# A change to a kernel

A Trainium2 kernel in raw Bass. Each change is traced through the code before it is run; then its result is given, and at the end why.

## The inputs

From the reference program:

~~~python
D_MODEL = 2048
BATCH = 1
SEQ = 512
DEPTH = 1
MEM_LEN = 256
HEAD_DIM = 128
N_CONV_GROUPS = 4
CONV_W = N_CONV_GROUPS * HEAD_DIM
CONV_K = 31
N_FOX_HEADS = 8
FOX_W = N_FOX_HEADS * HEAD_DIM
N_MEM_HEADS = 4
MEM_W = N_MEM_HEADS * HEAD_DIM
MIX_W = CONV_W + FOX_W + MEM_W
Q_BLOCK = 128
EPS = 1e-6
FORGET_BIAS_INIT = 2.0
SPLITS = (
    CONV_W,
    2 * CONV_W,
    3 * CONV_W,
    3 * CONV_W + FOX_W,
    3 * CONV_W + 2 * FOX_W,
    3 * CONV_W + 3 * FOX_W,
    3 * CONV_W + 3 * FOX_W + N_FOX_HEADS,
    3 * CONV_W + 4 * FOX_W + N_FOX_HEADS,
    3 * CONV_W + 4 * FOX_W + N_FOX_HEADS + MEM_W,
)
D_IN = 3 * CONV_W + 4 * FOX_W + N_FOX_HEADS + 2 * MEM_W
CHUNK = 64
MIX_WIDTH = D_MODEL
ATT_WIDTH = MIX_WIDTH // 2
HG_WIDTH = MIX_WIDTH - ATT_WIDTH
ATT_HEAD_DIM = 128
ATT_HEADS = ATT_WIDTH // ATT_HEAD_DIM
ATT_LEFT_CHUNKS = 8
ATT_BAND = ATT_LEFT_CHUNKS + 1
MAX_REL = 128
HG_EXPAND = 128
HG_HEADS = HG_WIDTH // HG_EXPAND
HG_KDIM = HG_EXPAND
def setup_inputs(seed=0):
    out = dict(first_inputs(seed))
    for name, value in second_inputs(seed + 1).items():
        if name != "x":
            out[name + "_2"] = value
    return out
def setup_inputs(seed=0):
    import zlib
    import numpy as np
    out = dict(_drawn_inputs(seed))
    spreads = {}
    factors = {'norm_g': 2.717,
     'mem_norm_g': 8.0,
     'b_f': 52.144,
     'conv_b': 7.751,
     'conv_ln_g': 5.496,
     'conv_ln_b': 8.0,
     'b_ada_2': 5.746,
     'q_norm_g_2': 8.0,
     'k_norm_g_2': 8.0,
     'rel_bias_2': 2.972,
     'lower_bounds_2': 2.842}
    for name, (base, spread) in spreads.items():
        noise = np.random.default_rng([zlib.crc32(name.encode()), seed]).standard_normal(out[name].shape)
        drawn = base * np.exp(spread * noise) if base else spread * noise
        out[name] = __import__('jax').numpy.asarray(drawn.astype(out[name].dtype))
    for name, factor in factors.items():
        out[name] = (out[name] * factor).astype(out[name].dtype)
    return out
~~~

## The kernel

This version passes the check below. Parts that the changes do not touch are left out, as marked.

~~~python
from contextlib import ExitStack
import concourse.bass as bass
from concourse import mybir
ALU = mybir.AluOpType
ACT = mybir.ActivationFunctionType
AX_X = mybir.AxisListType.X
F32 = mybir.dt.float32
F32R = mybir.dt.float32r
BF16 = mybir.dt.bfloat16
U16 = mybir.dt.uint16
P = 128
D = 2048
KT = D // P
S = 512
# ... lines 15 to 27 left out
NATT = 8
# ... lines 29 to 57 left out
TILE0 = {}
_t = 0
for _name, (_n, _w) in PHASES.items():
    TILE0[_name] = _t
# ... lines 62 to 75 left out
        self.sem, self.base, self.per = sem, {}, {}
# ... lines 77 to 84 left out
        self.eng, self.sem, self.n = eng, sem, 0
    def step(self, ins):
        self.n += 1
        ins.then_inc(self.sem, 1)
    def settle(self):
        if self.n:
            self.eng.wait_ge(self.sem, self.n)
# ... lines 92 to 97 left out
def build(nc, wt, ada, bias, xT, memT, pw, cols_d, consts_d, starts_d, masks_d, spill, c_row, cum_rows, out):
    ctx = ExitStack()
    with ctx:
        def sb(name, shape, dt=F32, stack=ctx):
            return stack.enter_context(nc.sbuf_tensor(name, shape, dt))
        def sem(name):
            return ctx.enter_context(nc.semaphore(name))
        act_hi = sb("act_hi", [P, KT, S], F32R)
        act_lo = sb("act_lo", [P, KT, S], F32R)
# ... lines 107 to 109 left out
        Y = sb("Y", [P, KT, S])
        raw = sb("raw", [P, 2, D])
        w_hi = sb("w_hi", [P, 2, D], F32R)
        w_lo = sb("w_lo", [P, 2, D], F32R)
# ... lines 114 to 118 left out
        mod = sb("mod", [P, 48])
# ... lines 120 to 122 left out
        gall = sb("gall", [P, KT])
# ... lines 124 to 127 left out
        ssq_a = sb("ssq_a", [P, S])
        ssq_b = sb("ssq_b", [P, S])
        r1 = sb("r1", [P, S])
        wk = sb("wk", [P, 4, S])
        ones_r = sb("ones_r", [P, P], F32R)
        ones, ident = consts[:, 0:P], consts[:, P:2 * P]
# ... lines 134 to 140 stand in the diff
        hP = mkv[:, 0, 0, :].rearrange("p (t n) -> p t n", t=2)
        hbk = mkv[:, 0, 2:4, :].rearrange("p a m -> p (a m)")
        with ExitStack() as early:
# ... lines 144 to 152 left out
        c_all = sb("c_all", [P, D], F32, first)
        cT = ssq_a
# ... lines 155 to 196 left out
        s_raw = [sem("s_raw0"), sem("s_raw1")]
# ... lines 198 to 202 left out
        w_hi_done = sem("w_hi_done")
        w_split = sem("w_split")
        proj_done = sem("proj_done")
        evac = [sem("evac0"), sem("evac1")]
        mem_split = sem("mem_split")
        moving = sem("moving")
        moving_hi = sem("moving_hi")
# ... lines 210 to 254 left out
        squares_ready = Count(sem("squares_ready"), out1=4)
        squares_added = Count(sem("squares_added"), out1=2)
        residual_tile = Count(sem("residual_tile"), out1=2)
# ... lines 258 to 273 left out
        scores_masked = Count(sem("scores_masked"), hg=1)
        kv_full = Count(sem("kv_full"), hg=2)
# ... lines 276 to 285 stand in the diff
                probsT_ready, value_ready, heads_full, heads_done, gate_in, gate_soft, gate_log, gate_sig,
                side_full, side_free, side_in, ln_ready, ln_soft, ln_log, ln_sig, pw_in, pw_full,
# ... lines 288 to 305 left out
        def tile_no(phase, i, j):
            return PHASES[phase][1] * i + (TILE0[phase] + j)
        def half(phase, i, j):
            return PHASES[phase][1] // 2 * i + (TILE0[phase] + j) // 2
        def slot(phase, j):
            return (TILE0[phase] + j) % 2
        def loop(eng, phase, body, peel=0, head=0, order=None):
            n = PHASES[phase][0]
            def once(i):
                if order is not None:
                    order.again()
                body(i)
                if order is not None:
                    order.settle()
            if order is not None:
                order.settle()
            for i in range(head):
                once(i)
            if n - peel - head > 1:
                with eng.Fori(head, n - peel) as i:
                    once(i)
            else:
                peel = n - head
            for i in range(n - peel, n):
                once(i)
        block = ctx.enter_context(nc.Block())
        @block.sync
        def _(sp):
            sp.dma_start(cols[:, :], cols_d).then_inc(s_cols, 16)
            for k in range(4):
                c = slice(k * S, (k + 1) * S)
                sp.dma_start(raw[:, 0, c], wt[0][:, c]).then_inc(s_first[k], 16)
                sp.dma_start(Y[:, k, :], xT[:, k, :]).then_inc(s_early[k], 16)
            sp.dma_start(raw[:, 1, :], wt[1]).then_inc(s_raw[1], 16)
            sp.dma_start(Y[:, 4:8, :], xT[:, 4:8, :]).then_inc(s_x[1], 16)
            sp.wait_ge(s_credits, 1)
            def load(phase, i, j, ahead=3):
# ... lines 343 to 345 left out
                sp.wait_ge(w_split, t + ahead)
                s = (TILE0[phase] + j + ahead) % 2
                sp.dma_start(raw[:, s, :], wt[t + ahead]).then_inc(s_raw[s], 16)
            load("quad", 0, 0, 2)
            for g in (2, 3):
                sp.dma_start(Y[:, 4 * g:4 * g + 4, :], xT[:, 4 * g:4 * g + 4, :]).then_inc(s_x[g], 16)
# ... lines 352 to 364 left out
            def ada_piece(g, slot):
# ... lines 366 to 369 left out
                sp.dma_start(ada_ring[:, slot, :], ada[g]).then_inc(s_ada[slot], 16)
# ... lines 371 to 387 left out
            def out1(i):
                for j in range(2):
                    load("out1", i, j)
                    ada_ahead("out1", i, j)
                    sp.wait_ge(residual_tile.sem, residual_tile.at("out1", i, j + 1))
                    sp.dma_start(spill[2 * i + j], Y[:, 2 * i + j, :]).then_inc(s_store[j], 16)
# ... lines 394 to 396 left out
            def att(i):
                sp.wait_ge(bias_used.sem, bias_used.at("att", i, 0))
                sp.dma_start(bt[:, :], bias[i]).then_inc(s_bias, 16)
# ... lines 400 to 404 left out
            loop(sp, "hg", lambda i: [load("hg", i, j) for j in range(4)])
# ... lines 406 to 410 left out
            def out2(i):
                for j in range(2):
# ... lines 413 to 415 left out
                    if not (isinstance(i, int) and i == 7):
                        sp.dma_start(stage2[:, j, :], spill[2 * i + (2 + j)]).then_inc(s_stage[j], 16)
            loop(sp, "out2", out2, peel=2)
            for j in range(2):
                sp.wait_ge(s_store[j], 16 * 16)
# ... lines 421 to 437 stand in the diff
                    mm(o, wh, lo[:, k, 0:n], start=False, stop=False)
                    last = mm(o, wl, hi[:, k, 0:n], start=False, stop=at == KT - 1)
                    if at == KT - 1:
                        last.then_inc(proj_done, 1)
                    elif used is not None:
                        last.then_inc(used, 1)
                    if hooks and at in hooks:
                        hooks[at]()
# ... lines 446 to 467 left out
            def quad():
                banks = (ps_s[:, 0, :], ps_s[:, 1, :], ps_t[:, 0, :], ps_t[:, 1, :])
                for k in range(KT):
# ... lines 471 to 473 left out
                    elif n == 0:
                        pe.wait_ge(w_split, TILE0["quad"] + g + 2)
                    pe.wait_ge(moving, 1 + k + 1)
                    if k == KT - 1:
                        side("xnorm", 0, 0, x_sum)
                    for m in range(4):
# ... lines 480 to 484 left out
                        if n == 3 and m == 3:
                            last.then_inc(proj_done, 1)
# ... lines 487 to 501 left out
            def scores(phase, i, t, q, k):
                pe.wait_ge(qk_ready.sem, qk_ready.at(phase, i, 1))
                pe.wait_ge(scores_free.sem, scores_free.at(phase, i, max(t - 1, 0)))
                w = P * (t + 1)
                mm(ps_s[:, t % 2, 0:w], q[:, t * P:(t + 1) * P], k[:, 0:w], start=True, stop=True,
                   skip_group_check=True).then_inc(scores_full.sem, 1)
# ... lines 508 to 578 left out
            project("gate", 0, 0, hooks={7: channel_sum(0)})
            project("gate", 0, 1, hooks={3: channel_sum(1)})
            project("gate", 0, 2)
            project("gate", 0, 3, used=x_used)
# ... lines 583 to 588 left out
                        last = mm(bank, pwt[:, c, m * P:(m + 1) * P], qkv[:, c, :], start=c == 0, stop=c == NCONV - 1)
                    last.then_inc(pw_full.sem, 1)
            late = [*range(4, KT), *range(4)]
# ... lines 592 to 599 stand in the diff
                mm(ps_x[:, :], ones, ssq_a[:, :], start=True, stop=False)
                pe.wait_ge(squares_ready.sem, squares_ready.at("out1", 7, 3))
                mm(ps_o[:, :], ones, wk[:, 3, :], start=False, stop=True).then_inc(norm2_sum, 1)
# ... lines 603 to 611 stand in the diff
                steps += [(j, k) for j in range(2) for k in range(LEAD, KT)]
# ... lines 613 to 619 stand in the diff
                    last = mm(ps_p[:, s, :], wl, act_hi[:, k, :], start=False, stop=k == KT - 1)
                    if k == KT - 1:
                        last.then_inc(proj_done, 1)
            def att(i):
                q, k, v = qkv2[:, 0, :], qkv2[:, 1, :], qkv2[:, 2, :]
                def square_sum(j):
# ... lines 626 to 632 stand in the diff
                    sums, scored = {4: lambda: square_sum(1)}, (10, 11, 14)
# ... lines 634 to 640 stand in the diff
                                            13: lambda: turn_probs("att", i, 1, tp2[:, 0, :]),
                                            14: lambda: turn_probs("att", i, 2, tp2[:, 0, :]),
                                            15: lambda: turn_probs("att", i, 3, tp2[:, 0, :])})
                weigh("att", i, 3, qkv2[:, 3, :], tp2[:, 1, :])
            loop(pe, "att", att, head=1)
            def hg(i):
# ... lines 647 to 700 left out
                project("hg", i, 3, hooks={0: level(4), 2: level(5), 4: level(6), 6: level(7),
                                           7: lambda: turn_value("hg", i, 1, hvT[:, :], QT),
                                           9: chunk_states, 10: turn_pairs, 13: within, 15: across},
                        used=h_used if isinstance(i, int) and i == 7 else None)
# ... lines 705 to 713 left out
        def _(act):
# ... lines 715 to 717 left out
            def split(phase, i, j, ahead=1):
                t = tile_no(phase, i, j) + ahead
                if isinstance(t, int) and t >= NTILES:
                    return
                s = (TILE0[phase] + j + ahead) % 2
                act.wait_ge(s_raw[s], 16 * (half(phase, i, j + ahead) + 1))
                act.wait_ge(proj_done, t if not isinstance(t, int) else max(t, 1))
                fn(w_hi[:, s, :], raw[:, s, :], ACT.Copy).then_inc(w_hi_done, 1)
# ... lines 726 to 738 left out
            def sigmoid(phase, i, j, k, src, dst):
                if src is None:
                    act.wait_ge(proj_done, tile_no(phase, i, j) + 2)
# ... lines 742 to 749 left out
            def x_hi(g):
                for k in range(4 * g, 4 * g + 4):
                    if g == 0:
                        act.wait_ge(s_first[k], 16)
                        c = slice(k * S, (k + 1) * S)
                        fn(w_hi[:, 0, c], raw[:, 0, c], ACT.Copy).then_inc(first_hi, 1)
# ... lines 756 to 758 left out
                    fn(act_hi[:, k, :], Y[:, k, :], ACT.Identity, scale=col("norm_g", k)).then_inc(moving_hi, 1)
            def x_squares(g):
                for k in range(4 * g, 4 * g + 4):
                    if k >= 2:
                        act.wait_ge(sq_y if k % 2 else sq_x, k // 2)
                    fn(wk[:, k % 2, :], Y[:, k, :], ACT.Square).then_inc(sqs, 1)
            def mem_highs(g):
                act.wait_ge(s_mem[g], 16)
                for k in range(4 * g, 4 * g + 4):
                    fn(mem_hi[:, k, :], mem_raw[:, k, :], ACT.Identity, scale=col("mem_norm_g", k)).then_inc(mem_high, 1)
# ... lines 769 to 803 left out
            rows(mem_norm, ps_x[:, 0:MEM], D, mem_total).then_inc(side_free.sem, 1)
# ... lines 805 to 813 left out
            def mem(i):
# ... lines 815 to 818 left out
                fn(mkv[:, 1, i, :], ps_x[:, 0:MEM], ACT.Copy).then_inc(side_free.sem, 1)
            loop(act, "mem", mem, head=1)
            act.wait_ge(proj_done, tile_no("mem", 3, 1) + 2)
            act.wait_ge(s_cum_rows, 16)
            act.dma_start(Y[:, 4:4 + NFOX, :], cum_rows.unsqueeze(0).broadcast_to([P, NFOX, S])).then_inc(s_cum_all, 16)
            act.wait_ge(s_c_row, 16)
            act.dma_start(c_all[:, :], c_row.rearrange("p k -> (p k)").unsqueeze(0).broadcast_to([P, D])).then_inc(
# ... lines 826 to 829 left out
            def memh(i):
# ... lines 831 to 833 left out
                fn(qkv[:, 3, 0:MEM], mkv[:, 1, i, :], ACT.Copy).then_inc(value_ready.sem, 1)
                act.wait_ge(max_ready.sem, max_ready.at("memh", i, 1))
                for t in range(QT):
                    e = fn(tp[:, 0, t * MEM:(t + 1) * MEM], ps_s[:, t // 2, t % 2 * MEM:(t % 2 + 1) * MEM], ACT.Exp,
                           bias=stat[:, 1, t:t + 1], accum_out=stat[:, 2, t:t + 1])
# ... lines 839 to 842 left out
                fn(stat[:, 4, 0:1], one_c, ACT.Copy).then_inc(exp_done.sem, 1)
                for j in range(MT):
                    act.wait_ge(probsT_full.sem, probsT_full.at("memh", i, j + 1))
                    fn(tp[:, 1, j * S:(j + 1) * S], ps_t[:, j, :], ACT.Copy).then_inc(probsT_ready.sem, 1)
# ... lines 847 to 853 left out
            fn(cn[:, :, :].rearrange("p t h -> p (t h)"), ps_x[:, 0:QT * NFOX], ACT.Copy).then_inc(side_free.sem, 1)
            def exps(phase, i, t, pr):
                act.wait_ge(max_ready.sem, max_ready.at(phase, i, t + 1))
                e = pr[:, CAUSAL[t]:CAUSAL[t] + P * (t + 1)]
                fn(e, e, ACT.Exp, bias=stat[:, 1, t:t + 1], accum_out=stat[:, 2, t:t + 1]).then_inc(exp_done.sem, 1)
            def probsT(phase, i, j, pt):
# ... lines 860 to 862 left out
                fn(pt[:, CAUSAL_T[j]:CAUSAL_T[j] + n], ps_t[:, j % 2, 0:n], ACT.Identity, scale=scale).then_inc(
                    probsT_ready.sem, 1)
            def value_out(phase, i, j, dst):
                act.wait_ge(proj_done, tile_no(phase, i, j) + 2)
                o.step(fn(dst, ps_p[:, slot(phase, j), :], ACT.Copy))
                o.settle()
                act.sem_inc(evac[slot(phase, j)], 1)
                act.sem_inc(value_ready.sem, 1)
            def value_turned(phase, i, k, dst):
                act.wait_ge(side_full.sem, side_full.at(phase, i, k))
                fn(dst, ps_x[:, :], ACT.Copy).then_inc(side_free.sem, 1)
# ... lines 874 to 892 left out
            for c in range(NCONV):
                fn(qkv[:, c, :], Y[:, c, :], ACT.Square).then_inc(ln_squares, 1)
# ... lines 895 to 898 left out
            def ln_silu(channels):
                for c in (*channels, channels[-1] + 1):
                    if c <= channels[-1]:
                        softplus(qkv[:, c, :], Y[:, c, :]).then_inc(ln_soft.sem, 1)
# ... lines 903 to 911 left out
            def y_hi(order_):
                for k in order_:
                    fn(act_hi[:, k, :], Y[:, k, :], ACT.Copy).then_inc(moving_hi, 1)
            act.wait_ge(heads_done.sem, heads_done.at("fox", 7, 1))
            for k in range(4, KT):
                if k == 10:
                    conv_gate(2)
                act.wait_ge(x_used, k + 1) if k < KT - 1 else act.wait_ge(proj_done, tile_no("out1", 0, 0) + 1)
                y_hi([k])
            conv_gate(3)
            split("out1", 0, 0)
# ... lines 923 to 925 left out
            def squares(i, j):
                act.wait_ge(residual_tile.sem, residual_tile.at("out1", i, j + 1))
                act.wait_ge(squares_added.sem, squares_added.at("out1", i, j))
                y, s = Y[:, 2 * i + j, :], j % 2
# ... lines 930 to 932 left out
            def out1(i):
                if not (isinstance(i, int) and i == 0):
                    split("out1", i, 0)
# ... lines 936 to 947 stand in the diff
            o.step(fn(wk[:, 2, :], ps_o[:, :], ACT.Ln, scale=1.0 / D, bias=col("eps_square")))
            o.settle()
            fn(wk[:, 2, :], wk[:, 2, :], ACT.Exp, scale=-0.5).then_inc(norm2_rows.sem, 1)
            for k in range(KT):
                if k == 2:
                    act.wait_ge(side_full.sem, side_full.at("norm2", 0, 1))
                    o.step(fn(r1[:, :], ps_x[:, :], ACT.Ln, scale=1.0 / D, bias=eps_c))
                    o.settle()
# ... lines 956 to 968 stand in the diff
                    if j == 0:
                        act.wait_ge(heads_done.sem, heads_done.at("att", i, 0))
                    src = ps_p[:, slot("att", j), :]
                    if isinstance(i, int) and j == 0:
                        src = qkv2[:, 0, :]
                        o.step(fn(src, ps_p[:, slot("att", j), :], ACT.Copy))
                        o.settle()
                        act.sem_inc(evac[slot("att", j)], 1)
                    o.step(fn(wk[:, 0, :], src, ACT.Square))
                    o.settle()
                    fn(sq2_hi[:, :], wk[:, 0, :], ACT.Copy).then_inc(squares_hi.sem, 1)
                def norm_rows(j):
                    act.wait_ge(side_full.sem, side_full.at("att", i, j + 1))
                    o.step(fn(wk[:, 1, :], ps_x[:, :], ACT.Ln, scale=1.0 / P, bias=eps_c))
                    o.settle()
# ... lines 984 to 990 stand in the diff
                    norm(0)
                    split("att", i, 1)
# ... lines 993 to 997 left out
                    exps("att", i, t, tp2[:, 0, :])
                value_out("att", i, 2, qkv2[:, 2, :])
                split("att", i, 3)
                exps("att", i, 3, tp2[:, 0, :])
# ... lines 1002 to 1006 left out
            def hg(i):
                split("hg", i, 0)
                act.wait_ge(proj_done, tile_no("hg", i, 0) + 2)
                softplus(wk[:, 1, :], ps_p[:, slot("hg", 0), :]).then_inc(gate_soft.sem, 1)
# ... lines 1011 to 1017 left out
                fn(hd[:, 0, :], wk[:, 0, :], ACT.Ln, scale=hcol[:, 1, bass.ds(i, 1)],
                   bias=hcol[:, 2, bass.ds(i, 1)]).then_inc(forget_log.sem, 1)
# ... lines 1020 to 1037 left out
                fn(hkn[:, :, :].rearrange("p t d -> p (t d)"), ps_x[:, :], ACT.Copy).then_inc(side_free.sem, 1)
# ... lines 1039 to 1044 left out
                if isinstance(i, int):
                    for k in range(KT - 1):
                        act.wait_ge(h_used, k + 1)
                        fn(act_hi[:, k, :], Y[:, k, :], ACT.Copy).then_inc(moving_hi, 1)
# ... lines 1049 to 1051 left out
                fn(sq3_hi[:, :], wk[:, 0, :], ACT.Copy).then_inc(squares_hi.sem, 1)
                if isinstance(i, int):
                    act.wait_ge(proj_done, tile_no("hg", i, 3) + 2)
                    softplus(wk[:, 2, :], ps_p[:, slot("hg", 3), :]).then_inc(gate_soft.sem, 1)
# ... lines 1056 to 1061 left out
                fn(ssq_a[:, :], ssq_a[:, :], ACT.Exp, scale=-0.5).then_inc(rms_rows.sem, 1)
# ... lines 1063 to 1066 left out
            act.wait_ge(proj_done, tile_no("out2", 0, 0) + 1)
            act.wait_ge(heads_done.sem, heads_done.at("hg", 7, 1))
            fn(act_hi[:, KT - 1, :], Y[:, KT - 1, :], ACT.Copy).then_inc(moving_hi, 1)
            def out2(i):
                if not (isinstance(i, int) and i == 0):
                    split("out2", i, 0)
                split("out2", i, 1)
            loop(act, "out2", out2, peel=1, head=1)
        @block.vector
        def _(dve):
            o = Order(dve, own["dve"])
            tt, ts, stt = dve.tensor_tensor, dve.tensor_scalar, dve.scalar_tensor_tensor
# ... lines 1079 to 1081 left out
            def split(phase, i, j, ahead=1):
                t = tile_no(phase, i, j) + ahead
                if isinstance(t, int) and t >= NTILES:
                    return
# ... lines 1086 to 1099 stand in the diff
                dve.wait_ge(gate_sig.sem, gate_sig.at(phase, i, k))
            dve.wait_ge(s_credits, 1)
            dve.wait_ge(s_cols, 16)
            def x_lo(g):
                for k in range(4 * g, 4 * g + 4):
                    if g == 0:
                        dve.wait_ge(first_hi, k + 1)
                        c = slice(k * S, (k + 1) * S)
                        last = tt(w_lo[:, 0, c], raw[:, 0, c], w_hi[:, 0, c].bitcast(F32), ALU.subtract)
                        last.then_inc(first_split, 1)
                    dve.wait_ge(moving_hi, 1 + k + 1)
                    stt(act_lo[:, k, :], Y[:, k, :], col("norm_g", k), act_hi[:, k, :].bitcast(F32), ALU.mult,
                        ALU.subtract).then_inc(moving, 1)
                if g == 0:
                    dve.wait_ge(first_split, 4)
                    dve.sem_inc(w_split, 1)
                    dve.sem_inc(w_hi_done, 1)
# ... lines 1117 to 1129 left out
            def log_sigmoid_z(phase, i, k, z, dst):
                dve.wait_ge(gate_soft.sem, gate_soft.at(phase, i, k))
                stt(dst, z, 0.0, dst, ALU.min, ALU.subtract).then_inc(gate_log.sem, 1)
                dve.wait_ge(gate_sig.sem, gate_sig.at(phase, i, k))
            def mem_lows(g):
                for k in range(4 * g, 4 * g + 4):
                    dve.wait_ge(mem_high, k + 1)
                    dve.wait_ge(mem_sq, k + 1)
                    stt(mem_lo[:, k, :], mem_raw[:, k, :], col("mem_norm_g", k), mem_hi[:, k, :].bitcast(F32), ALU.mult,
                        ALU.subtract).then_inc(mem_split, 1)
# ... lines 1140 to 1157 left out
            tt(hcol[:, 4, :], l1, hcol[:, 0, :], ALU.subtract).then_inc(conv_in, 1)
            banks = (ps_s[:, 0, :], ps_s[:, 1, :], ps_t[:, 0, :], ps_t[:, 1, :])
            dve.wait_ge(side_free.sem, side_free.at("xnorm", 0, 1))
            for n in range(2):
                dve.wait_ge(quad_done, 2 * n + 1)
                gate_z("quad", 0, n + 1, banks[2 * n], wk[:, 1, :])
                dve.wait_ge(proj_done, 5) if n else dve.wait_ge(quad_done, 2)
# ... lines 1165 to 1170 left out
            def conv(i):
# ... lines 1172 to 1174 left out
                dve.wait_ge(proj_done, tile_no("conv", i, 0) + 2)
# ... lines 1176 to 1182 left out
                dve.wait_ge(proj_done, tile_no("conv", i, 1) + 2)
# ... lines 1184 to 1187 left out
            dve.wait_ge(evac[slot("conv", 1)], half("conv", 1, 1) + 2)
# ... lines 1189 to 1200 left out
            dve.wait_ge(proj_done, tile_no("flog", 0, 0) + 2)
# ... lines 1202 to 1212 left out
            dve.tensor_tensor_scan(cT[0:NFOX, :], wk[0:NFOX, 3, :], wk[0:NFOX, 2, :], 0.0, ALU.mult,
                                   ALU.add).then_inc(side_in.sem, 1)
            def mem_value(i):
                s0 = slot("mem", 0)
                dve.wait_ge(proj_done, tile_no("mem", i, 0) + 2)
# ... lines 1218 to 1227 left out
            stt(c_act[:, :], col("c_2", 0, KT), 0.0, c_act[:, :], ALU.min, ALU.subtract).then_inc(gate_log.sem, 1)
# ... lines 1229 to 1308 left out
            def ada_step(phase, i, j):
                per, g0 = ADA_PER[phase], ADA_G0[phase]
                for n in range(sum(ADA_AT[phase][:j]), sum(ADA_AT[phase][:j + 1])):
                    w = ada_ring[:, n % 2, :]
                    dve.wait_ge(s_ada[n % 2], 8 * per * i + 16 * ((g0 + n) // 2 + 1))
                    dve.tensor_tensor_reduce(
                        out=w, in0=w, in1=c_all[:, n % 2 * ADA_PIECE:(n % 2 + 1) * ADA_PIECE], scale=1.0, scalar=0.0,
                        op0=ALU.mult, op1=ALU.add, accum_out=halves[:, n:n + 1]).then_inc(ada_used, 1)
# ... lines 1317 to 1326 left out
            def fox(i):
# ... lines 1328 to 1330 left out
                dve.wait_ge(proj_done, tile_no("fox", i, 0) + 2)
                do(stt(qkv[:, 0, :], ps_p[:, slot("fox", 0), :], SCALE, r1[:, :], ALU.mult, ALU.mult))
                dve.sem_inc(evac[slot("fox", 0)], 1)
# ... lines 1334 to 1337 left out
                dve.wait_ge(proj_done, tile_no("fox", i, 1) + 2)
                do(tt(qkv[:, 1, :], ps_p[:, slot("fox", 1), :], r1[:, :], ALU.mult))
                dve.sem_inc(evac[slot("fox", 1)], 1)
# ... lines 1341 to 1354 left out
                tt(Y[:, 4 + i, :], ps_o[:, :], wk[:, 3, :], ALU.mult).then_inc(heads_done.sem, 1)
# ... lines 1356 to 1359 left out
            def conv_z(j):
                dve.wait_ge(proj_done, tile_no("gate", 0, j) + 2)
                gate_z("gate", 0, j + 1, ps_p[:, slot("gate", j), :], wk[:, 1, :])
                dve.sem_inc(evac[slot("gate", j)], 1)
# ... lines 1364 to 1366 left out
            def channels_added(c4):
# ... lines 1368 to 1371 left out
                tt(wk[:, 3, :], wk[:, 3, :], c4[:, 3, :], ALU.add).then_inc(side_in.sem, 1)
# ... lines 1373 to 1395 left out
            def ln_silu(channels):
                for c in (*channels, channels[-1] + 1):
                    if c <= channels[-1]:
                        dve.wait_ge(ln_soft.sem, ln_soft.at("gate", 0, c + 1))
                        stt(qkv[:, c, :], Y[:, c, :], 0.0, qkv[:, c, :], ALU.min, ALU.subtract).then_inc(ln_log.sem, 1)
# ... lines 1401 to 1413 left out
            def y_lo(order_):
                for k in order_:
                    lows[0] += 1
                    dve.wait_ge(moving_hi, 1 + KT + lows[0])
                    tt(act_lo[:, k, :], Y[:, k, :], act_hi[:, k, :].bitcast(F32), ALU.subtract).then_inc(moving, 1)
# ... lines 1419 to 1433 left out
            do(tt(hcol[:, 5, :], hcol[:, 3, :], hcol[:, 4, :], ALU.add))
            do(dve.reciprocal(hcol[:, 5, :], hcol[:, 5, :]))
            do(tt(hcol[:, 0, :], hcol[:, 3, :], hcol[:, 5, :], ALU.mult))
            do(ts(hcol[:, 1, :], hcol[:, 0, :], -1.0, 1.0, ALU.mult, ALU.add))
            do(ts(hcol[:, 2, :], hcol[:, 0, :], LB_LEAST, None, ALU.max))
            do(ts(gall[:, :], mod[:, KT:2 * KT], 1.0, None, ALU.add))
            do(tt(gall[:, :], gall[:, :], col("norm_g_2", 0, KT), ALU.mult))
            tt(c_act[:, :], col("final_g", 0, KT), col("final_g", 0, KT), ALU.mult).then_inc(gain_square, 1)
            do(tt(gall[:, :], gall[:, :], col("final_g", 0, KT), ALU.mult))
            do(ts(hcol[:, 6, 0:1], col("q_norm_g_2"), SCALE, None, ALU.mult))
            def out1(i):
                for j in range(2):
                    s = slot("out1", j)
# ... lines 1447 to 1452 stand in the diff
                    o.settle()
# ... lines 1454 to 1477 stand in the diff
                dve.wait_ge(squares_hi.sem, squares_hi.at(phase, i, j + 1))
                tt(lo, wk[:, 0, :], hi.bitcast(F32), ALU.subtract).then_inc(side_in.sem, 1)
            def att(i):
                def normed(j, gcol):
                    dve.wait_ge(rms_rows.sem, rms_rows.at("att", i, j + 1))
                    s = slot("att", j)
                    if isinstance(i, int) and j == 0:
                        do(stt(qkv2[:, j, :], qkv2[:, j, :], gcol, wk[:, 1, :], ALU.mult, ALU.mult))
                    else:
                        do(stt(qkv2[:, j, :], ps_p[:, s, :], gcol, wk[:, 1, :], ALU.mult, ALU.mult))
# ... lines 1488 to 1490 left out
                def add_bias(t, e):
                    w = P * (t + 1)
                    n = min(w, 2 * P)
                    if w > n:
# ... lines 1495 to 1501 stand in the diff
                    square_lo("att", i, 0, sq2_hi[:, :], sq2_lo[:, :])
                    split("att", i, 1)
# ... lines 1504 to 1514 left out
                dve.wait_ge(max_ready.sem, max_ready.at("att", i, 4))
# ... lines 1516 to 1519 left out
                dve.wait_ge(heads_full.sem, heads_full.at("att", i, 1))
                tt(Y[:, i, :], ps_o[:, :], wk[:, 3, :], ALU.mult).then_inc(heads_done.sem, 1)
            loop(dve, "att", att, head=1, order=o)
            o.settle()
            o.again()
            do(dve.memset(hA[:, :, :], 0.0))
            do(dve.memset(hP[:, :, :], 0.0))
# ... lines 1527 to 1533 stand in the diff
                square_lo("hg", i, 0, sq3_hi[:, :], sq3_lo[:, :])
                y2_lo(range(11, KT - 1))
                s, t = slot("hg", 3), tile_no("out2", 0, 1)
                w = slot("out2", 1)
                dve.wait_ge(gate_soft.sem, gate_soft.at("hg", i, 3))
                stt(wk[:, 2, :], ps_p[:, s, :], 0.0, wk[:, 2, :], ALU.min, ALU.subtract).then_inc(gate_log.sem, 1)
                dve.wait_ge(s_raw[w], 16 * (half("out2", 0, 1) + 1))
                dve.wait_ge(proj_done, t)
                dve.tensor_copy(w_hi[:, w, :], raw[:, w, :]).then_inc(w_hi_done, 1)
                dve.wait_ge(rms_rows.sem, rms_rows.at("hg", i, 1))
                do(stt(wk[:, 0, :], ps_o[:, :], col("hg_norm_g_2"), ssq_a[:, :], ALU.mult, ALU.mult))
# ... lines 1545 to 1547 left out
                tt(Y[:, 8 + i, :], wk[:, 0, :], wk[:, 3, :], ALU.mult).then_inc(heads_done.sem, 1)
                dve.wait_ge(w_hi_done, t + 2)
                tt(w_lo[:, w, :], raw[:, w, :], w_hi[:, w, :].bitcast(F32), ALU.subtract).then_inc(w_split, 1)
            def hg(i):
# ... lines 1552 to 1561 left out
                dve.tensor_tensor_scan(hb[:, :], starts[:, :], hd[:, 0, :], 0.0, ALU.mult, ALU.add).then_inc(decay_ready.sem, 1)
                dve.wait_ge(decay_ready.sem, decay_ready.at("hg", i, 1))
                do(tt(hbk, hb[:, :], wk[:, 1, :], ALU.add))
                def diff(n):
                    d = hd[:, n % 2, :]
                    if n == 0:
                        r = blocks(hb[:, :], HCHUNK)[:, :, HCHUNK - 1:HCHUNK].broadcast_to([P, NCH, HCHUNK])
                        tt(blocks(d, HCHUNK), blocks(hbk, HCHUNK), r, ALU.subtract).then_inc(level_diff.sem, 1)
# ... lines 1570 to 1577 left out
                    tt(right_halves(d, h), right_halves(hb[:, :], h), r, ALU.subtract).then_inc(level_diff.sem, 1)
# ... lines 1579 to 1633 left out
                tt(Y[:, 8 + i, :], wk[:, 2, :], wk[:, 3, :], ALU.mult).then_inc(heads_done.sem, 1)
# ... lines 1635 to 1639 left out
            def out2(i):
                for j in range(2):
# ... lines 1642 to 1648 left out
                    dve.wait_ge(proj_done, tile_no("out2", i, j) + 2)
# ... lines 1650 to 1656 left out
        def _(pool):
# ... lines 1658 to 1663 left out
            pool.sem_inc(s_raw[0], 16)
# ... lines 1665 to 1674 left out
            for k in range(KT):
# ... lines 1676 to 1683 left out
                else:
# ... lines 1685 to 1687 left out
                    o.step(tt(mem_total, mem_total, mem_norm, ALU.add))
                    o.settle()
                    pool.sem_inc(mem_added, 1)
            def out1(i):
                for j in range(1 if isinstance(i, int) and i == 7 else 2):
                    pool.wait_ge(squares_ready.sem, squares_ready.at("out1", i, 2 * j + 2))
                    o.step(tt(ssq_a[:, :], ssq_a[:, :], wk[:, j, :], ALU.add))
                    o.step(tt(ssq_b[:, :], ssq_b[:, :], wk[:, 2 + j, :], ALU.add))
# ... lines 1696 to 1705 stand in the diff
                    pool.wait_ge(level_exps.sem, level_exps.at("hg", i, n + 1))
                    h = HALVES[n - 1]
# ... lines 1708 to 1714 left out
            loop(pool, "hg", hg, order=o)
            pool.wait_ge(level_in.sem, level_in.at("hg", 7, NLEV - 1))
def _tiles(np, w, starts):
    out = np.zeros((len(starts), P, KT, P), np.float32)
    for n, s in enumerate(starts):
        c = w[:, s:min(s + P, w.shape[1])] if not isinstance(s, tuple) else w[:, s[0]:s[1]]
        out[n, :, :, :c.shape[1]] = c.reshape(KT, P, c.shape[1]).transpose(1, 0, 2)
    return out.reshape(len(starts), P, D)
def kernel(**inputs):
# ... lines 1724 to 1786 left out
    bias = np.empty((NATT, P, 2 * P + 1), np.float32)
# ... lines 1788 to 1814 left out
~~~

## The check

Each version is built for the chip and then run in the instruction-level simulator with its race detector on. The run must end, and the outputs must be finite and agree with the reference within bounds. A version can fail by a data race, a semaphore race, a deadlock, NaN or inf, wrong values, a read of memory that it has not written, or a refusal by the build. The simulator fills memory that was never written with NaN and refuses most reads of bytes that still belong to an earlier tile.

## Change 1, to the kernel above

~~~diff
--- before.py
+++ after.py
@@ -134,7 +134,7 @@
         causal_b = masks[:, 0, :]
         def col(name, k=0, n=1):
             return cols[:, COLS[name][0] + k:COLS[name][0] + k + n]
-        h_ring = ((wk[:, 0, :], ssq_a[:, :]), (wk[:, 1, :], wk[:, 3, :]))
+        h_ring = (wk[:, 0, :], wk[:, 1, :], ssq_a[:, :], wk[:, 3, :])
         one_c, eps_c = col("one"), col("eps")
         mkv = sb("mkv", [P, 2, NMEMH, MEM])
         ada_ring = mkv[:, :, :, :].rearrange("p a h m -> p a (h m)")
@@ -276,10 +276,13 @@
         states_ready = Count(sem("states_ready"), hg=1)
         s_out = sem("s_out")
         s_starts = sem("s_starts")
-        h_full = sem("h_full")
         x_used = sem("x_used")
         h_used = sem("h_used")
-        h_odd = sem("h_odd")
+        o_used = sem("o_used")
+        quarter_hi = sem("quarter_hi")
+        quarter_split = sem("quarter_split")
+        half_hi = sem("half_hi")
+        half_split = sem("half_split")
         credited = [w_hi_done, w_split, proj_done, *evac, moving, moving_hi] + [
             c.sem for c in (
                 qk_ready, scores_full, scores_free, max_ready, exp_done, probs_ready, probsT_full,
@@ -421,17 +424,21 @@
         @block.tensor
         def _(pe):
             mm = pe.matmul
-            def project(phase, i, j, hi=act_hi, lo=act_lo, n=S, order=range(KT), hooks=None, use=None, used=None):
+            def project(phase, i, j, hi=act_hi, lo=act_lo, n=S, order=range(KT), hooks=None, use=None, used=None,
+                        halved=False):
                 s = slot(phase, j)
-                pe.wait_ge(w_split, tile_no(phase, i, j) + 2)
+                if halved:
+                    pe.wait_ge(half_split, 1)
+                else:
+                    pe.wait_ge(w_split, tile_no(phase, i, j) + 2)
                 pe.wait_ge(evac[s], half(phase, i, j) + 1)
                 for at, k in enumerate(order):
                     if use == "y":
                         pe.wait_ge(moving, 1 + KT + at + 1)
-                    elif use == "h":
-                        pe.wait_ge(h_odd, at // 2 + 1) if at % 2 else pe.wait_ge(moving, 1 + 2 * KT + at // 2 + 1)
+                    elif halved and at == KT // 2:
+                        pe.wait_ge(w_split, tile_no(phase, i, j) + 2)
                     elif use == "y2":
-                        pe.wait_ge(moving, 1 + 2 * KT + KT // 2 + at + 1)
+                        pe.wait_ge(moving, 1 + 3 * KT + at + 1)
                     wh, wl = w_hi[:, s, k * P:(k + 1) * P], w_lo[:, s, k * P:(k + 1) * P]
                     o = ps_p[:, s, 0:n]
                     mm(o, wh, hi[:, k, 0:n], start=at == 0, stop=False)
@@ -592,8 +599,11 @@
             def out1(i):
                 first = isinstance(i, int) and i == 0
                 project("out1", i, 0, order=late, use="y", hooks={10: pointwise} if first else None)
-                project("out1", i, 1, order=late, use="y")
-            loop(pe, "out1", out1, head=1)
+                if isinstance(i, int) and i == 7:
+                    project("out1", i, 1, used=o_used)
+                else:
+                    project("out1", i, 1, order=late, use="y")
+            loop(pe, "out1", out1, head=1, peel=1)
             def both_sums():
                 pe.wait_ge(squares_added.sem, squares_added.at("out1", 7, 1))
                 mm(ps_o[:, :], ones, ssq_b[:, :], start=True, stop=False)
@@ -603,9 +613,9 @@
                 pe.wait_ge(squares_ready.sem, squares_ready.at("out1", 7, 4))
                 return mm(ps_x[:, :], ones, wk[:, 1, :], start=False, stop=True)
             side("norm2", 0, 0, both_sums)
-            LEAD = 10
+            LEAD = 13
             def first_pair():
-                pe.wait_ge(w_split, tile_no("att", 0, 1) + 2)
+                pe.wait_ge(w_split, tile_no("att", 0, 0) + 2)
                 for j in range(2):
                     pe.wait_ge(evac[slot("att", j)], half("att", 0, j) + 1)
                 steps = [(j, k) for k in range(LEAD) for j in range(2)]
@@ -613,7 +623,11 @@
                 for j, k in steps:
                     s = slot("att", j)
                     if j == 0:
-                        pe.wait_ge(h_odd, k // 2 + 1) if k % 2 else pe.wait_ge(moving, 1 + 2 * KT + k // 2 + 1)
+                        pe.wait_ge(moving, 1 + 2 * KT + k + 1)
+                    elif k == 12:
+                        pe.wait_ge(w_split, tile_no("att", 0, 1) + 2)
+                    elif k % 4 == 0:
+                        pe.wait_ge(quarter_split, k // 4 + 1)
                     wh, wl = w_hi[:, s, k * P:(k + 1) * P], w_lo[:, s, k * P:(k + 1) * P]
                     mm(ps_p[:, s, :], wh, act_hi[:, k, :], start=k == 0, stop=False)
                     mm(ps_p[:, s, :], wh, act_lo[:, k, :], start=False, stop=False)
@@ -626,7 +640,7 @@
                     side("att", i, j, sum_rows(sq2_hi[:, :], sq2_lo[:, :], "att", i, j))
                 if isinstance(i, int):
                     first_pair()
-                    sums, scored = {1: lambda: square_sum(0), 6: lambda: square_sum(1)}, (11, 12, 15)
+                    sums, scored = {3: lambda: square_sum(0), 9: lambda: square_sum(1)}, (13, 14, 15)
                 else:
                     project("att", i, 0)
                     project("att", i, 1, hooks={4: lambda: square_sum(0)})
@@ -634,7 +648,8 @@
                 project("att", i, 2, hooks={**sums,
                                             scored[0]: lambda: scores("att", i, 0, q, k),
                                             scored[1]: lambda: scores("att", i, 1, q, k),
-                                            scored[2]: lambda: scores("att", i, 2, q, k)})
+                                            scored[2]: lambda: scores("att", i, 2, q, k)},
+                        halved=isinstance(i, int))
                 project("att", i, 3, hooks={1: lambda: scores("att", i, 3, q, k),
                                             4: lambda: turn_value("att", i, 2, v, QT),
                                             12: lambda: turn_probs("att", i, 0, tp2[:, 0, :]),
@@ -936,12 +951,21 @@
                     squares(i, -1)
                 split("out1", i, 1)
                 squares(i, 0)
+                if isinstance(i, int) and i == 7:
+                    w = slot("att", 1)
+                    act.wait_ge(s_raw[w], 16 * (half("att", 0, 1) + 1))
+                    for q in range(3):
+                        act.wait_ge(o_used, 4 * q + 4)
+                        c = slice(q * S, (q + 1) * S)
+                        fn(w_hi[:, w, c], raw[:, w, c], ACT.Copy).then_inc(quarter_hi, 1)
             act.wait_ge(gain_square, 1)
             o.step(fn(c_act[:, :], c_act[:, :], ACT.Ln, bias=eps_c))
             o.settle()
             o.step(fn(c_act[:, :], c_act[:, :], ACT.Exp, scale=0.5))
-            loop(act, "out1", out1, head=1, order=o)
+            loop(act, "out1", out1, head=1, peel=1, order=o)
             squares(8, -1)
+            act.wait_ge(proj_done, tile_no("out1", 7, 1) + 2)
+            fn(w_hi[:, slot("att", 1), 3 * S:4 * S], raw[:, slot("att", 1), 3 * S:4 * S], ACT.Copy).then_inc(w_hi_done, 1)
             o.settle()
             o.again()
             act.wait_ge(norm2_sum, 1)
@@ -956,13 +980,7 @@
                     act.sem_inc(side_free.sem, 1)
                     o.step(fn(r1[:, :], r1[:, :], ACT.Exp, scale=-0.5))
                 act.wait_ge(norm2_tiles.sem, norm2_tiles.at("norm2", 0, k + 1))
-                h = h_ring[k % 2][k // 2 % 2]
-                if k % 2 == 0:
-                    fn(act_hi[:, k, :], h, ACT.Identity, bias=mod[:, k:k + 1]).then_inc(moving_hi, 1)
-                else:
-                    o.step(fn(h, h, ACT.Identity, bias=mod[:, k:k + 1]))
-                    o.settle()
-                    fn(act_hi[:, k, :], h, ACT.Copy).then_inc(h_full, 1)
+                fn(act_hi[:, k, :], h_ring[k % 4], ACT.Identity, bias=mod[:, k:k + 1]).then_inc(moving_hi, 1)
             def att(i):
                 def norm(j):
                     act.wait_ge(proj_done, tile_no("att", i, j) + 2)
@@ -984,7 +1002,11 @@
                     act.sem_inc(side_free.sem, 1)
                     fn(wk[:, 1, :], wk[:, 1, :], ACT.Exp, scale=-0.5).then_inc(rms_rows.sem, 1)
                 if isinstance(i, int):
-                    split("att", i, 1)
+                    w = slot("att", 2)
+                    act.wait_ge(s_raw[w], 16 * (half("att", 0, 2) + 1))
+                    act.wait_ge(proj_done, tile_no("att", 0, 0) + 2)
+                    fn(w_hi[:, w, 0:D // 2], raw[:, w, 0:D // 2], ACT.Copy).then_inc(half_hi, 1)
+                    fn(w_hi[:, w, D // 2:D], raw[:, w, D // 2:D], ACT.Copy).then_inc(w_hi_done, 1)
                     norm(0)
                 else:
                     split("att", i, 0)
@@ -1086,14 +1108,9 @@
                 s = (TILE0[phase] + j + ahead) % 2
                 dve.wait_ge(w_hi_done, t + 2)
                 tt(w_lo[:, s, :], raw[:, s, :], w_hi[:, s, :].bitcast(F32), ALU.subtract).then_inc(w_split, 1)
-            def split_whole(phase, i, j, ahead=1):
-                t = tile_no(phase, i, j) + ahead
-                s = (TILE0[phase] + j + ahead) % 2
-                dve.wait_ge(s_raw[s], 16 * (half(phase, i, j + ahead) + 1))
-                dve.wait_ge(proj_done, t)
-                dve.tensor_copy(w_hi[:, s, :], raw[:, s, :]).then_inc(w_hi_done, 1)
-                dve.wait_ge(w_hi_done, t + 2)
-                tt(w_lo[:, s, :], raw[:, s, :], w_hi[:, s, :].bitcast(F32), ALU.subtract).then_inc(w_split, 1)
+            def split_part(s, c, done, n, count):
+                dve.wait_ge(done, n)
+                tt(w_lo[:, s, c], raw[:, s, c], w_hi[:, s, c].bitcast(F32), ALU.subtract).then_inc(count, 1)
             def log_sigmoid(phase, i, j, k, dst):
                 dve.wait_ge(gate_soft.sem, gate_soft.at(phase, i, k))
                 stt(dst, ps_p[:, slot(phase, j), :], 0.0, dst, ALU.min, ALU.subtract).then_inc(gate_log.sem, 1)
@@ -1447,6 +1464,9 @@
                     if not (isinstance(i, int) and i + j == 0):
                         split("out1", i, j)
                     ada_step("out1", i, j)
+                    if isinstance(i, int) and i + j == 8:
+                        for q in range(3):
+                            split_part(slot("att", 1), slice(q * S, (q + 1) * S), quarter_hi, q + 1, quarter_split)
                     dve.wait_ge(proj_done, tile_no("out1", i, j) + 2)
                     dve.wait_ge(s_stage[j], 16 * i + 16)
                     o.step(tt(Y[:, 2 * i + j, :], ps_p[:, s, :], stage1[:, j, :], ALU.add))
@@ -1454,24 +1474,28 @@
                     dve.sem_inc(evac[s], 1)
                     dve.sem_inc(residual_tile.sem, 1)
                 ada_out("out1", i)
-            loop(dve, "out1", out1, head=1, order=o)
+            loop(dve, "out1", out1, head=1, peel=1, order=o)
             o.settle()
             o.again()
-            split_whole("att", 0, 0)
+            split_part(slot("att", 1), slice(3 * S, 4 * S), w_hi_done, tile_no("att", 0, 1) + 2, w_split)
             dve.wait_ge(norm2_rows.sem, norm2_rows.at("norm2", 0, 1))
-            def h_lo(k):
-                dve.wait_ge(moving_hi, 1 + 2 * KT + k // 2 + 1)
-                stt(act_lo[:, k, :], h_ring[0][k // 2 % 2], mod[:, k:k + 1], act_hi[:, k, :].bitcast(F32), ALU.add,
-                    ALU.subtract).then_inc(moving, 1)
-            for k in range(KT):
+            def h_scaled(k):
                 if k == 1:
                     dve.wait_ge(side_full.sem, side_full.at("norm2", 0, 1))
                 if k >= 4:
-                    dve.wait_ge(h_odd, k // 2 - 1) if k % 2 else dve.wait_ge(moving, 1 + 2 * KT + k // 2 - 1)
-                stt(h_ring[k % 2][k // 2 % 2], Y[:, k, :], gall[:, k:k + 1], wk[:, 2, :], ALU.mult, ALU.mult).then_inc(
+                    dve.wait_ge(moving, 1 + 2 * KT + k - 3)
+                stt(h_ring[k % 4], Y[:, k, :], gall[:, k:k + 1], wk[:, 2, :], ALU.mult, ALU.mult).then_inc(
                     norm2_tiles.sem, 1)
-                if k % 2:
-                    h_lo(k - 1)
+            def h_lo(k):
+                dve.wait_ge(moving_hi, 1 + 2 * KT + k + 1)
+                stt(act_lo[:, k, :], h_ring[k % 4], mod[:, k:k + 1], act_hi[:, k, :].bitcast(F32), ALU.add,
+                    ALU.subtract).then_inc(moving, 1)
+            h_scaled(0)
+            h_scaled(1)
+            for k in range(KT):
+                h_lo(k)
+                if k + 2 < KT:
+                    h_scaled(k + 2)
             for j in range(2):
                 dve.wait_ge(s_store[j], 16 * 8)
             def square_lo(phase, i, j, hi, lo):
@@ -1495,7 +1519,8 @@
                         o.step(ts(e[:, 0:w - n], ps_s[:, t % 2, 0:w - n], bt[:, 2 * P:2 * P + 1], None, ALU.add))
                     return tt(e[:, w - n:w], ps_s[:, t % 2, w - n:w], bt[:, 2 * P - n:2 * P], ALU.add)
                 if isinstance(i, int):
-                    split("att", i, 1)
+                    split_part(slot("att", 2), slice(0, D // 2), half_hi, 1, half_split)
+                    split_part(slot("att", 2), slice(D // 2, D), w_hi_done, tile_no("att", 0, 2) + 2, w_split)
                     square_lo("att", i, 0, sq2_hi[:, :], sq2_lo[:, :])
                 else:
                     split("att", i, 0)
@@ -1527,7 +1552,7 @@
             dve.wait_ge(s_starts, 16)
             def y2_lo(tiles):
                 for k in tiles:
-                    dve.wait_ge(moving_hi, 1 + 2 * KT + KT // 2 + k + 1)
+                    dve.wait_ge(moving_hi, 1 + 3 * KT + k + 1)
                     tt(act_lo[:, k, :], Y[:, k, :], act_hi[:, k, :].bitcast(F32), ALU.subtract).then_inc(moving, 1)
             def last_head(i):
                 y2_lo(range(11))
@@ -1696,10 +1721,6 @@
                     o.settle()
                     pool.sem_inc(squares_added.sem, 1)
             loop(pool, "out1", out1, peel=1, order=o)
-            for n in range(KT // 2):
-                pool.wait_ge(h_full, n + 1)
-                tt(act_lo[:, 2 * n + 1, :], h_ring[1][n % 2], act_hi[:, 2 * n + 1, :].bitcast(F32),
-                   ALU.subtract).then_inc(h_odd, 1)
             def hg(i):
                 pool.wait_ge(query_ready.sem, query_ready.at("hg", i, 1))
                 for n in range(1, NLEV):
~~~

### Trace

Step 1. Hunks in order.
- `h_ring` is flattened to four SBUF tiles.
- `h_full` and `h_odd` go; `o_used`, `quarter_hi`, `quarter_split`, `half_hi` and `half_split` come.
- `project` gains `halved`, and the "y2" base becomes `1 + 3 * KT`.
- PE `out1` peels i=7 and runs its j=1 with `used=o_used`.
- `first_pair` gets LEAD 13 and new waits. `att` hooks move to 3/9 and 13/14/15.
- ACT `out1` peels 7 and copies three quarters of `w_hi` for att(0,1), with the fourth after the loop.
- The ACT norm2 loop writes every `act_hi` tile directly.
- ACT att(0) splits tile att(0,2) in halves.
- DVE: `split_part` replaces `split_whole`; quarters; `h_scaled`/`h_lo` pipelined; halves; `y2_lo` base.
- Pool loses its odd-tile loop.

Step 2. Numbering. Let T = TILE0["att"]. Then out1(7,0)=T-2, out1(7,1)=T-1, and att(0,j)=T+j. `proj_done` and `w_split` carry one credit, so value t+2 means tile t is done. Out1 has 16 tiles, so slot("att",1) equals slot("out1",1). Tile T+1 therefore overwrites the slot of tile T-1, which is still in use.

Step 3. Does a quarter of `w_hi` get overwritten while PE reads it? Tile T-1 now uses the default order k=0..15. The third matmul of each k carries `last.then_inc(used, 1)`, for at=0..14. ACT for q=0 waits `o_used` 4, so k=0..3 are done, which is columns 0..511, exactly `slice(0, S)`. q=1 waits 8 and q=2 waits 12. The last quarter waits `proj_done` at tile_no(out1,7,1)+2 = T+1. The Trainium skill's TensorE page states that matmuls complete in program order, so the third matmul covers both operands. With order `late` this would have failed; the peeled branch passes no `order`.

Step 4. Is anything lost by dropping `use="y"` there? Those waits ask for up to 1+KT+16 on `moving`, already met in out1(0,0) by the same queue, and the tiles do not change in between. Nothing is lost.

Step 5. Source and `w_lo` of the quarters. ACT waits `s_raw[w]` at 16*(half(att,0,1)+1), the same number `split` would form for T+1. That DMA is `load("out1",7,0)`, which waits `w_split` T+1: tile T-1 is split, so its `raw` is free. DVE at `i + j == 8` (only i=7, j=1; the head gives at most 1) waits `quarter_hi` 1, 2, 3 and writes `w_lo`, whose PE reads ended before `o_used` allowed ACT in. The last part waits `w_hi_done` T+3. ACT's increments: T gives T+2 and the fourth quarter gives T+3. DVE then raises `w_split` to T+3. The reload of `raw` with T+3 waits for T+3, after every quarter's ACT and DVE read; the vector queue is in order.

Step 6. A cycle in out1(7)? ACT issues split T (needs tile T-2), squares of residual 14 (DVE's j=0 step), then the quarters (PE tile T-1). PE tile T-1 needs `w_split` T+1, given in DVE's j=0, and its evac. DVE j=1: split T, `ada_step`, the quarters, then `proj_done` T+1. SP's load of T+2 needs `w_split` T+2, which DVE raises before `ada_step`. `squares(8,-1)` needs the residual DVE issues after the quarters; the quarters need only ACT instructions issued before it. The fourth quarter follows, and DVE waits for it only after its loop. No cycle.

Step 7. `first_pair`. j=0 waits `moving` 1+2KT+k+1. j=1 waits `quarter_split` 1, 2, 3 at k=0, 4, 8 and `w_split` T+3 at k=12. Is k=12 inside a j=1 step that precedes all its users? LEAD is 13, so yes; k=13..15 come later. Tile T is covered by the opening wait T+2. Completion order is T then T+1, since the tail runs j=0 first.

Step 8. The h ring. The old `h_ring[k % 2][k // 2 % 2]` gives wk0, wk1, ssq_a, wk3 for k=0..3, equal to the new list. h_scaled(0) writes wk0 after `norm2_rows`, hence after `norm2_sum` and `squares_added`. h_scaled(1) first waits `side_full` of norm2, which follows the matmul reading wk1; ssq_a and wk3 were read earlier in that PE sequence. Trips: h_lo(0) waits `moving_hi` 1+2KT+1, supplied by ACT after `norm2_tiles` 1. h_scaled(4) is issued after h_lo(2) and waits 1+2KT+1, h_lo(0). That wait also covers ACT's read of wk0, because h_lo(0) waited for it. Middle: h_scaled(9) waits for h_lo(5), issued before h_lo(7). Last: h_scaled(15) after h_lo(13) waits for h_lo(11). Each wait looks back, so the queue moves.

Step 9. `act_hi` is overwritten for k=0 while tile T-1 runs? ACT has passed `proj_done` T+1, and DVE writes `act_lo` after `moving_hi`. Closed. The value is (h + mod) - act_hi, the low half of the same sum for all k. The operands are SBUF float32 with a [P,1] scalar, legal on DVE.

Step 10. Removing the odd path also removes `o.settle()` at odd k, which used to cover the `Exp` on `r1`. That step remains counted in `o`, and `loop` with `order=o` runs `order.settle()` before the first trip, att(0), so the code still waits for it. Readers of `r1` after that are in unprinted lines.

Step 11. Counts. `moving` and `moving_hi` reach 1+3KT after x, y and h; both `y2` in PE and `y2_lo` use 1+3KT. No printed user of `h_odd`, `h_full` or use="h" remains. Pool goes on to hg, guarded by `query_ready`.

Step 12. Halves for T+2. ACT waits `s_raw` for T+2 and `proj_done` T+2 (tile T done), writes 1024 columns with `half_hi`, then the rest, raising `w_hi_done` to T+4. DVE: half 0 on `half_hi` 1; half 1 on T+4, raising `w_split` to T+4. PE starts on `half_split` 1 and at==8 (column 1024) waits T+4. The boundary matches. SP's load of T+4 waits T+4.

Step 13. Hooks at 3 and 9: the square sum of j=0 needs ACT norm(0) and DVE `square_lo`, neither needing tile T+2. Sum 1 needs tile T+1, done in `first_pair`. Scores at 13, 14 and 15 follow sum 1, so q and k can be normalised before them. The hook at 15 runs after `proj_done` is attached. norm(0) writes wk0 after tile T is done, which needed every h tile, so ring reads have ended.

Step 14. `Order` with the extra peel: each trip runs again, body, settle, as the head trip does. The three net new semaphores are small beside the 256 on the core, of which some are reserved, though the total is not printed.

Step 15. No fault was found. The riskiest new access is ACT's early write of `w_hi` under running tile T-1, closed by `act.wait_ge(o_used, 4 * q + 4)` with the natural k order. What remains is risk in unprinted lines. The forecast is a pass.

Verdict before the run: it passes the check (chance of passing: 87 in 100).

### Result

The version passed the check.

## Why change 1 passed

A near version failed with a data race:

~~~text
RaceCondition: Single-core race (core 0)
READ(raw) without proper synchronization with prior op WRITE(raw) that updates s_raw0 to 656, but this READ only waited on s_raw0 >= 640. The prior op is SDMA packets on HWDGE queue of SP (qSPDynamicHW) engines 0,1,2,3,4,5,6,7,8,9,10,11,12,13,14,15 (#228 on engine 0).
Prior Instruction I-422 :  SP DMACopy out=[dt.float32@raw_set:[[4096, 128], [1, 2048]], R64[SP_bcreg0_lo:SP_bcreg0_hi]] in=[dt.float32@wt_dram_set:R[SP_tmp_420][[2048, 128], [1, 2048]], R64[SP_bcreg0_lo:SP_bcreg0_hi]] queue=qSPDynamicHW mode=Copy oob_is_err=True cce_op=AluOpType.bypass single_packet=False ant_dge_precooked=True  update:S[s_raw0]+=16
[cut]
~~~

From that version to this one (the hunks that bear on the fault; 2 others are left out):

~~~diff
--- before.py
+++ after.py
@@ -953,9 +953,10 @@
                 squares(i, 0)
                 if isinstance(i, int) and i == 7:
-                    act.wait_ge(s_raw[1], 16 * (half("att", 0, 1) + 1))
+                    w = slot("att", 1)
+                    act.wait_ge(s_raw[w], 16 * (half("att", 0, 1) + 1))
                     for q in range(3):
                         act.wait_ge(o_used, 4 * q + 4)
                         c = slice(q * S, (q + 1) * S)
-                        fn(w_hi[:, 1, c], raw[:, 1, c], ACT.Copy).then_inc(quarter_hi, 1)
+                        fn(w_hi[:, w, c], raw[:, w, c], ACT.Copy).then_inc(quarter_hi, 1)
             act.wait_ge(gain_square, 1)
             o.step(fn(c_act[:, :], c_act[:, :], ACT.Ln, bias=eps_c))
@@ -1002,8 +1003,9 @@
                     fn(wk[:, 1, :], wk[:, 1, :], ACT.Exp, scale=-0.5).then_inc(rms_rows.sem, 1)
                 if isinstance(i, int):
-                    act.wait_ge(s_raw[0], 16 * (half("att", 0, 2) + 1))
+                    w = slot("att", 2)
+                    act.wait_ge(s_raw[w], 16 * (half("att", 0, 2) + 1))
                     act.wait_ge(proj_done, tile_no("att", 0, 0) + 2)
-                    fn(w_hi[:, 0, 0:D // 2], raw[:, 0, 0:D // 2], ACT.Copy).then_inc(half_hi, 1)
-                    fn(w_hi[:, 0, D // 2:D], raw[:, 0, D // 2:D], ACT.Copy).then_inc(w_hi_done, 1)
+                    fn(w_hi[:, w, 0:D // 2], raw[:, w, 0:D // 2], ACT.Copy).then_inc(half_hi, 1)
+                    fn(w_hi[:, w, D // 2:D], raw[:, w, D // 2:D], ACT.Copy).then_inc(w_hi_done, 1)
                     norm(0)
                 else:
@@ -1476,5 +1478,5 @@
             o.settle()
             o.again()
-            split_part(1, slice(3 * S, 4 * S), w_hi_done, tile_no("att", 0, 1) + 2, w_split)
+            split_part(slot("att", 1), slice(3 * S, 4 * S), w_hi_done, tile_no("att", 0, 1) + 2, w_split)
             dve.wait_ge(norm2_rows.sem, norm2_rows.at("norm2", 0, 1))
             def h_scaled(k):
@@ -1518,6 +1520,6 @@
                     return tt(e[:, w - n:w], ps_s[:, t % 2, w - n:w], bt[:, 2 * P - n:2 * P], ALU.add)
                 if isinstance(i, int):
-                    split_part(0, slice(0, D // 2), half_hi, 1, half_split)
-                    split_part(0, slice(D // 2, D), w_hi_done, tile_no("att", 0, 2) + 2, w_split)
+                    split_part(slot("att", 2), slice(0, D // 2), half_hi, 1, half_split)
+                    split_part(slot("att", 2), slice(D // 2, D), w_hi_done, tile_no("att", 0, 2) + 2, w_split)
                     square_lo("att", i, 0, sq2_hi[:, :], sq2_lo[:, :])
                 else:
~~~

The fragile place is the hand-placed split of att tiles 1 and 2: buffer index, `s_raw` semaphore and threshold must name the same tile. Here `w = slot("att", 1)` and `w = slot("att", 2)` select both the buffer and `s_raw[w]`, matching SP's `s = (TILE0[phase] + j + ahead) % 2`. PE reads through the same `slot`.

The near version wrote 1 for tile 1 and 0 for tile 2. That differs from this version only if `TILE0["att"]` is odd, so the real slots are 0 and 1. Its ACT waited `s_raw[0]` at `16 * (half("att", 0, 2) + 1)`. The message's 640 makes that half 39, so tile 2 is 79, tile 0 is 77 and tile 1 is 78. The next tile for raw slot 0 is 80, whose load brings `s_raw0` to 656. Its gate is `w_split` 80, raised by the fourth quarter's `split_part`, which in the near version read slot 1 and ordered nothing against the later slot 0 read. Likely pair: SP's load of tile 80 and ACT's copy from `raw[:, 0, 0:D // 2]`; the message does not name the reader.

The rule behind the message: a read of a reloaded buffer must be ordered after the load it needs, and the next load into that buffer after the read. In this version the slot 0 reads end before that gate opens. The early overwrite of `w_hi` is held by `o_used` at `4 * q + 4` and the natural k order.

The trace in hindsight. The forecast was right. Step 5 decided it: it matched `s_raw[w]`, its threshold, the load of T+1 and the gate on the reload with T+3. Step 12 did the same for T+2. Step 3 recounts correctly: `o_used` 4, 8 and 12 free columns 0 to 511, 512 to 1023 and 1024 to 1535. The trace never worked out the parity of `TILE0["att"]`; it did not need to, since every index goes through `slot`. Step 10 left readers of `r1` and step 14 the semaphore total to unprinted lines; the simulator pass shows neither broke the check. Chip behaviour: not run.

To carry over. When a split of a double-buffered tile is moved or cut into parts by hand, work out the tile's parity and check that buffer index, load semaphore and threshold name the same tile, and that the reload's gate follows every part's read.
